# A change to a kernel

A Trainium2 kernel in Tile for eight cores. Each change is traced through the code before it is run; then its result is given, and at the end why.

## The inputs

From the reference program:

~~~python
D_MODEL = 1024
BATCH = 1
SEQ = 512
DEPTH = 1
D_CONV = D_MODEL
CONV_WIDTH = 3
HEAD_DIM = 64
N_HEADS = D_MODEL // HEAD_DIM
N_KV_HEADS = N_HEADS // 8
GROUP = N_HEADS // N_KV_HEADS
WINDOW = 128
BLOCK = 128
N_BUCKETS = 32
MAX_DISTANCE = 128
D_FF = 4 * D_MODEL
EPS = 1e-6
NEG_INF = -1e30
Q_COLS = N_HEADS * HEAD_DIM
KV_COLS = N_KV_HEADS * HEAD_DIM
IN_COLS = 3 * D_CONV + Q_COLS + 2 * KV_COLS + 2 * D_MODEL
SPLITS = (D_CONV, 2 * D_CONV, 3 * D_CONV,
          3 * D_CONV + Q_COLS,
          3 * D_CONV + Q_COLS + KV_COLS,
          3 * D_CONV + Q_COLS + 2 * KV_COLS,
          3 * D_CONV + Q_COLS + 2 * KV_COLS + D_MODEL)
kernel_name = "hybrid_conv_swa_gated_block"
_drawn_inputs = setup_float32
def setup_float32(seed: int = 0) -> dict:
    key = jax.random.key(0)
    ks = jax.random.split(key, 14)
    f32 = jnp.float32
    nrm = lambda k, shape, scale: jax.random.normal(k, shape, f32) * scale
    return {
        "x": nrm(ks[0], (BATCH, SEQ, D_MODEL), 1.0),
        "attn_norm_g": 1.0 + nrm(ks[1], (DEPTH, D_MODEL), 0.05),
        "w_in": nrm(ks[2], (DEPTH, D_MODEL, IN_COLS), D_MODEL ** -0.5),
        "conv_w": nrm(ks[3], (DEPTH, CONV_WIDTH, D_CONV), CONV_WIDTH ** -0.5),
        "w_conv_out": nrm(ks[4], (DEPTH, D_CONV, D_MODEL), D_CONV ** -0.5),
        "attn_sinks": nrm(ks[5], (DEPTH, N_HEADS), 0.5),
        "rel_bias": nrm(ks[6], (N_BUCKETS, N_HEADS), 0.5),
        "w_attn_out": nrm(ks[7], (DEPTH, Q_COLS, D_MODEL), Q_COLS ** -0.5),
        "w_o": nrm(ks[8], (DEPTH, D_MODEL, D_MODEL), D_MODEL ** -0.5),
        "mlp_norm_g": 1.0 + nrm(ks[9], (DEPTH, D_MODEL), 0.05),
        "w_up": nrm(ks[10], (DEPTH, D_MODEL, D_FF), D_MODEL ** -0.5),
        "w_down": nrm(ks[11], (DEPTH, D_FF, D_MODEL), D_FF ** -0.5),
        "final_norm_g": 1.0 + nrm(ks[12], (D_MODEL,), 0.05),
    }
def setup_float32(seed=0):
    import zlib
    import numpy as np
    out = dict(_drawn_inputs(seed))
    spreads = {}
    factors = {'attn_sinks': 8.0}
    for name, (base, spread) in spreads.items():
        noise = np.random.default_rng([zlib.crc32(name.encode()), seed]).standard_normal(out[name].shape)
        drawn = base * np.exp(spread * noise) if base else spread * noise
        out[name] = __import__('jax').numpy.asarray(drawn.astype(out[name].dtype))
    for name, factor in factors.items():
        out[name] = (out[name] * factor).astype(out[name].dtype)
    return out
def setup_inputs():
    return {k: jnp.asarray(v).astype(jnp.bfloat16) for k, v in setup_float32(0).items()}
~~~

## The kernel

This version passes the check below.

~~~python
import numpy as np
import ml_dtypes
import concourse.bass as bass
from concourse import mybir
BF = mybir.dt.bfloat16
F32 = mybir.dt.float32
ACT = mybir.ActivationFunctionType
ALU = mybir.AluOpType
EIGHT = ("core_a", "core_b", "hbm")
EPS = 1e-6
D = 1024
ORDER = """
sqD sqA sd dg CT TA cTE TB tA0 BP tA2 Xh0 CW tA3 warm1456 bpE cwE tA1 tab0 Xh1 Xh2 Xh3 brv TR snk g2h Qa0 KVa0
snkP KVa1 xlE KVb0 L_cbr Qb0 L_wux Qa1 Qc0 Qb1 KVc0 Qd0 KVd0 L_wuc KVb1 qA0 Qc1 BQ0 BQ1 kE0 KVc1 bqE1 KVd1
L_fold bqE0 VT1 S0 L_wga S1 kE1 VT0 vE1 Qd1 MX10 vE0 UX1 qA1 MX11 EX10 L_wco UX0 MX01 uxE1 EX11 MX00 L_wub
EX01 NR10 UC0 NR11 EX00 NR01 uxE0 L_wo NR00 PT10 PT01 S2 pe0 pE01 PT00 S3 pE10 L_wao PT11 UC1 pE00 pE11 c10
MX31 L_wgc AV0 c20 AV1 EX31 UB0 MX20 aE0 aE1 c30 Xa0 MX21 GA0 zE0 EX21 MX30 Xz0 UB1 Xq H_wup0 EX20 NR21 gaE0
pe1 EX30 GC0 NR31 c11 L_wup0 NR30 YA0 NR20 gcE0 c21 YC0 yaE0 PT31 PT21 ycE0 GC1 pE31 pE21 mx0 c31 Xm0 VT2 VT3
WR0 PT30 vE2 vE3 PT20 zE1 gcE1 GA1 pE30 Xz1 pE20 AV2 AV3 aE2 WO0 aE3 Xa1 gaE1 x1A0 YC1 Xx0 H_wup1 tab warm1080
ycE1 L_wup1 YA1 x1D0 Xo0 H_wdn0 U01 L_wdn0 yaE1 U00 rA01 mx1 L_wdn1 rD01 U02 rA00 xp0 rD00 U03 Xm1 H_sel rA02
rD02 XR0 rA03 L_sel xrA0 WR1 rD03 FN0 L_gf D0001 v0 D0000 xrD0 dE0001 D0010 dE0000 D0011 dE0010 WO1 dE0011
Xr000 Xr001 FR001 D0111 x1A1 FR000 FS000 Xx1 x1D1 dE0111 FS001 uA000 D0110 Xo1 uA001 FE00 w000 FF00 w001 D0101
sd00 fin001 D0100 fin000 dE0110 Xf00 xp1 U111 dE0101 Xr011 dE0100 U100 Xr010 FR010 U131 out00 U121 rA111 XR1
U110 rA121 rD111 xrA1 rD121 FS010 rA131 rA100 FN1 rD131 U120 uA010 rD100 rA110 w010 FR011 U130 rA120 v1 rD110
FS011 rD120 rA130 U101 xrD1 uA011 rD130 FE01 rA101 FF01 D1000 sd01 rD101 D1011 fin010 dE1000 D1010 w011 dE1011
fin011 D1001 Xf01 D1101 dE1010 dE1001 D1100 Xr101 dE1101 Xr100 D1110 dE1100 D1111 Xr110 dE1110 out01 FR100
FS100 dE1111 Xr111 FR101 FS101 uA100 Xs111 FR110 FS110 uA101 w100 FE10 uA110 FF10 w101 FR111 FS111 sd10 FT111
w110 FE11 fin101 warm566 fin100 uA111 Xf10 FF11 w111 sd11 fin111 fin110 Xf11 out10 Xf11b out11 out11b
""".split()
def input_shard_spec():
    return {
        "x": (None, EIGHT, None),
        "conv_w": (None, None, EIGHT),
        "w_conv_out": (None, None, EIGHT),
        "w_attn_out": (None, None, EIGHT),
        "w_o": (None, None, EIGHT),
        "w_up": (None, None, EIGHT),
        "w_down": (None, EIGHT, None),
        "mlp_norm_g": (None, EIGHT),
        "attn_sinks": (None, EIGHT),
        "rel_bias": (None, EIGHT),
    }
def _bucket(dist):
    n = np.maximum(dist, 0)
    ratio = np.log(np.maximum(n, 16).astype(np.float32) / 16) / np.log(128 / 16)
    large = np.minimum(16 + (ratio * 16).astype(np.int32), 31)
    return np.where(n < 16, n, large).astype(np.int32)
def _consts():
    bf = ml_dtypes.bfloat16
    cb = np.zeros((128, 384), np.float32)
    sel = np.zeros((128, 4, 192), np.float32)
    cb[:, 0:128] = np.eye(128)
    cb[:, 128:256] = np.eye(128)[::-1]
    cb[:, 256:384] = 2.0 * np.eye(128)
    for q in range(4):
        for a in range(128):
            sel[a, q, 64 + 4 * (a % 16) + q] = 1.0
    fold = np.zeros((128, 128), np.float32)
    for a in range(128):
        fold[a, a - a % 4 : a - a % 4 + 4] = 1.0
    oh = np.zeros((33, 384), np.float32)
    for m in range(384):
        dist = 255 - m
        if 0 <= dist < 128:
            oh[int(_bucket(np.array(dist))), m] = 1.0
        else:
            oh[32, m] = -1e30
    return cb.astype(bf), sel.astype(bf), fold, oh.astype(bf)
def kernel(tc, ins, outs):
    nc = tc.nc
    out = outs[0]
    G = [list(range(8))]
    cb_np, sel_np, fold_np, oh_np = _consts()
    cb_d = nc.inline_tensor(cb_np, name="cst_bf")
    sel_d = nc.inline_tensor(sel_np, name="cst_sel")
    fold_d = nc.inline_tensor(fold_np, name="cst_fold")
    oh_d = nc.inline_tensor(oh_np, name="cst_oh")
    from contextlib import ExitStack
    with ExitStack() as es:
        P = es.enter_context(tc.sbuf_pool(name="sb", bufs=1))
        PS = es.enter_context(tc.psum_pool(name="ps", bufs=7))
        PW = es.enter_context(tc.psum_pool(name="psw", bufs=1))
        def sb(shape, dt, name):
            return P.tile(shape, dt, name=name)
        def psum(shape, name):
            return PS.tile(shape, F32, name=name, tag="b")
        xs = sb([64, 1024], BF, "xs")
        cb = sb([128, 384], BF, "cb")
        sel = sb([128, 4, 192], BF, "sel")
        fold = sb([128, 128], F32, "fold")
        oh = sb([33, 384], BF, "oh")
        rb = sb([33, 2], BF, "rb")
        rows = sb([8, 128], BF, "rows")
        cwr = sb([3, 128], BF, "cwr")
        g2c = sb([128, 1], BF, "g2c")
        sink = sb([128, 2], BF, "sink")
        gf = sb([128, 256], BF, "gf")
        wkv = sb([128, 8, 128], BF, "wkv")
        wq, wub, wuc, wux, wgc, wga = [sb([128, 8, 128], BF, n) for n in ("wq", "wub", "wuc", "wux", "wgc", "wga")]
        wco, wao, wo = [sb([128, 8, 128], BF, n) for n in ("wco", "wao", "wo")]
        wup = sb([128, 8, 512], BF, "wup")
        wdn = sb([128, 4, 1024], BF, "wdn")
        hl = [sb([128, 128], BF, f"hl{n}") for n in range(4)]
        hg = [sb([128, 8, 128], BF, f"hg{n}") for n in range(4)]
        xl = sb([128, 512], BF, "xl")
        xr = sb([128, 8, 64], BF, "xr")
        zT = [sb([128, 256], BF, f"zT{j}") for j in range(2)]
        zg = [sb([128, 8, 256], BF, f"zg{j}") for j in range(2)]
        aT = [sb([128, 256], BF, f"aT{j}") for j in range(2)]
        ag = [sb([128, 8, 256], BF, f"ag{j}") for j in range(2)]
        mT = [sb([128, 256], BF, f"mT{j}") for j in range(2)]
        mg = [sb([128, 8, 256], BF, f"mg{j}") for j in range(2)]
        x1T = [sb([128, 256], BF, f"x1T{j}") for j in range(2)]
        x1s = [sb([128, 256], BF, f"x1s{j}") for j in range(2)]
        x1g = [sb([128, 8, 256], BF, f"x1g{j}") for j in range(2)]
        x1o = [sb([128, 8, 2, 16], BF, f"x1o{j}") for j in range(2)]
        part = [[[sb([128, 512], BF, f"part{j}{i}{h}") for h in range(2)] for i in range(2)] for j in range(2)]
        recv = [[[sb([128, 512], BF, f"recv{j}{i}{h}") for h in range(2)] for i in range(2)] for j in range(2)]
        fin = [[sb([128, 256], BF, f"fin{j}{i}") for i in range(2)] for j in range(2)]
        fing = [[sb([128, 8, 256], BF, f"fing{j}{i}") for i in range(2)] for j in range(2)]
        fing2 = sb([128, 8, 256], BF, "fing2")
        part2 = [sb([128, 256], BF, f"part2{c}") for c in range(2)]
        recv2 = [sb([128, 256], BF, f"recv2{c}") for c in range(2)]
        flat = lambda a: [t for b in a for t in (flat(b) if isinstance(b, list) else [b])]
        shared = hg + [xr] + zg + ag + mg + x1g + x1o + flat(recv) + flat(fing) + [fing2] + recv2
        cc = es.enter_context(tc.collective(replica_groups=G, shared_outs=[t[:] for t in shared], sems=29))
        sems = iter(cc.sems)
        es.enter_context(tc.manual_schedule())
        def bcast(dst, src, **kw):
            s = next(sems)
            inc = cc.remote_dma_broadcast_einops(dst[:], src[:], remote_sem=s, **kw)
            cc.wait_inc(s, inc, acquire=[dst[:]])
        AGP = dict(repeat="R (p k) f -> S (R p) k f", sizes=dict(k=8))
        win = ins["w_in"][0].rearrange("(k p) c -> p k c", p=128)
        SP, AC, PE, DV, PO = nc.sync, nc.scalar, nc.tensor, nc.vector, nc.gpsimd
        SP.dma_start(out=xs[:], in_=ins["x"][0])
        AC.dma_start(out=cb[:, 0:128], in_=cb_d[:, 0:128])
        AC.dma_start(out=oh[:], in_=oh_d[:, :])
        AC.dma_start(out=rb[0:32, :], in_=ins["rel_bias"][:, :])
        pid = SP.partition_id()
        kv = pid // 4
        PO.memset(rb[32:33, :], 1.0)
        PO.dma_start(out=rows[:], in_=ins["attn_norm_g"][0].rearrange("(k p) -> k p", p=128))
        PO.dma_start(out=cwr[:], in_=ins["conv_w"][0])
        PO.dma_start(out=g2c[:], in_=ins["mlp_norm_g"].rearrange("o p -> p o"))
        PO.dma_start(out=sink[:], in_=ins["attn_sinks"][0:1, :].to_broadcast([128, 2]))
        SP.dma_start(out=wkv[:, :, 0:64], in_=win[:, :, bass.ds(kv * 64 + 4096, 64)])
        SP.dma_start(out=wkv[:, :, 64:128], in_=win[:, :, bass.ds(kv * 64 + 4224, 64)])
        SP.dma_start(out=wq[:], in_=win[:, :, bass.ds(pid * 128 + 3072, 128)])
        ident = cb[:, 0:128]
        flip = cb[:, 128:256]
        ident2 = cb[:, 256:384]
        epst = sb([128, 1], F32, "epst")
        dmy = sb([128, 1], F32, "dmy")
        DV.memset(epst[:], EPS)
        AC.activation(out=dmy[:], in_=epst[:], func=ACT.Abs_reciprocal_sqrt)
        wm = sb([128, 512], BF, "wm")
        DV.memset(wm[:], 0.0)
        wps = PW.tile([128, 512], F32, name="wps")
        def warm(cols):
            while cols > 0:
                c = min(cols, 512)
                PE.matmul(wps[:, 0:c], lhsT=wm[:, 0:128], rhs=wm[:, 0:c], start=True, stop=True)
                cols -= c
        warm(8 * 512 + 256)
        qT = sb([128, 2, 512], BF, "qT")
        vt = sb([128, 4, 192], BF, "vt")
        DV.memset(qT[64:128, :, :], 0.0)
        DV.memset(vt[:], 0.0)
        pe = sb([128, 514], F32, "pe")
        PO.memset(pe[:, 0:2], 0.0)
        op, ps = {}, {}
        def stage(name):
            def deco(f):
                op[name] = f
                return f
            return deco
        junkA, junkD = [sb([128, 768], BF, f"junk{n}") for n in "AD"]
        junkF = sb([128, 256], F32, "junkF")
        kT = sb([128, 512], BF, "kT")
        sT = [[sb([128, 257], F32, f"sT{b}{h}") for h in range(2)] for b in range(4)]
        bias = [sb([128, 256], F32, f"bias{h}") for h in range(2)]
        sinkf = sb([128, 2], F32, "sinkf")
        brow = sb([2, 384], BF, "brow")
        brev = sb([128, 2, 256], BF, "brev")
        g1 = sb([128, 8], F32, "g1")
        cw = sb([128, 3], F32, "cw")
        g2h = sb([128, 1], F32, "g2h")
        def load(name, dst, src, first=None):
            @stage("L_" + name)
            def _():
                SP.dma_start(out=dst, in_=src)
            @stage("H_" + name)
            def _():
                PO.memset(first if first is not None else dst[:, 0, 0:1], 0.0)
        wcol = lambda o: win[:, :, bass.ds(pid * 128 + o, 128)]
        wupv = ins["w_up"][0].rearrange("(k p) c -> p k c", p=128)
        wdnv = ins["w_down"][0].rearrange("(k p) c -> p k c", p=128)
        load("cbr", cb[:, 128:], cb_d[:, 128:], first=cb[:, 128:129])
        load("wuc", wuc[:], wcol(1024))
        load("wux", wux[:], wcol(2048))
        load("wub", wub[:], wcol(0))
        load("wga", wga[:], wcol(5376))
        load("wgc", wgc[:], wcol(4352))
        load("wao", wao[:], ins["w_attn_out"][0].rearrange("(p k) c -> p k c", p=128))
        load("wco", wco[:], ins["w_conv_out"][0].rearrange("(p k) c -> p k c", p=128))
        load("wo", wo[:], ins["w_o"][0].rearrange("(p k) c -> p k c", p=128))
        load("fold", fold[:], fold_d[:, :], first=fold[:, 0:1])
        load("sel", sel[:], sel_d[:, :, :])
        load("gf", gf[:], ins["final_norm_g"].rearrange("(q f) -> q f", q=4).unsqueeze(0).to_broadcast([32, 4, 256]), first=gf[:, 0:1])
        load("wup0", wup[:, :, 0:256], wupv[:, :, 0:256], first=wup[:, 0, 0:1])
        load("wup1", wup[:, :, 256:512], wupv[:, :, 256:512], first=wup[:, 0, 256:257])
        load("wdn0", wdn[:, 0:2], wdnv[:, 0:2], first=wdn[:, 0, 0:1])
        load("wdn1", wdn[:, 2:4], wdnv[:, 2:4], first=wdn[:, 2, 0:1])
        @stage("BP")
        def _():
            ps["bp"] = psum([128, 512], "bp")
            PE.matmul(ps["bp"][0:2, 0:384], lhsT=rb[:, :], rhs=oh[:, :], start=True, stop=True)
        @stage("CT")
        def _():
            ps["cT"] = psum([128, 8], "cT_ps")
            PE.matmul(ps["cT"][:], lhsT=rows[:], rhs=cb[0:8, 0:8], start=True, stop=True)
        @stage("CW")
        def _():
            ps["cw"] = psum([128, 3], "cw_ps")
            PE.matmul(ps["cw"][:], lhsT=cwr[:], rhs=cb[0:3, 0:3], start=True, stop=True)
        @stage("cwE")
        def _():
            DV.tensor_copy(out=cw[:], in_=ps["cw"][:])
        @stage("bpE")
        def _():
            AC.copy(out=brow[:], in_=ps["bp"][0:2, 0:384])
        @stage("brv")
        def _():
            for h in range(2):
                a = brow[h : h + 1, :]
                if h == 1:
                    PO.memset(cb[:, 128:129], 0.0)
                PO.dma_start(out=brev[:, h, :], in_=bass.AP(a.tensor, a.offset, [[a.ap[0][0], 1], [1, 128], [1, 256]]))
        @stage("cTE")
        def _():
            DV.tensor_copy(out=g1[:], in_=ps["cT"][:])
        def bq(h):
            @stage(f"BQ{h}")
            def _():
                ps["bq", h] = psum([128, 256], "bq")
                PE.matmul(ps["bq", h][:], lhsT=flip, rhs=brev[:, h, :], start=True, stop=True)
            @stage(f"bqE{h}")
            def _():
                if h == 0:
                    AC.copy(out=bias[h][:], in_=ps["bq", h][:])
                else:
                    DV.tensor_copy(out=bias[h][:], in_=ps["bq", h][:])
        bq(0)
        bq(1)
        @stage("snk")
        def _():
            DV.tensor_copy(out=sinkf[:], in_=sink[:])
        @stage("snkP")
        def _():
            for b in range(4):
                for h in range(2):
                    PO.tensor_copy(out=sT[b][h][:, 256:257], in_=sink[:, h : h + 1])
        sa, sc, rs = [sb([64, 1], F32, n) for n in ("sa", "sc", "rs")]
        dg = sb([64, 64], BF, "dg")
        @stage("sqA")
        def _():
            AC.activation(out=junkA[0:64, 0:256], in_=xs[:, 0:256], func=ACT.Square, accum_out=sa[:])
        @stage("sqD")
        def _():
            DV.tensor_tensor_reduce(out=junkD[0:64, :], in0=xs[:, 256:], in1=xs[:, 256:], scale=1.0 / D, scalar=EPS, op0=ALU.mult, op1=ALU.add, accum_out=sc[:])
        @stage("sd")
        def _():
            AC.activation(out=rs[:], in_=sa[:], func=ACT.Abs_reciprocal_sqrt, scale=1.0 / D, bias=sc[:])
        @stage("dg")
        def _():
            DV.tensor_scalar(out=dg[:], in0=ident[0:64, 0:64], scalar1=rs[:], scalar2=None, op0=ALU.mult)
        def T(n):
            p = ps["T", n] = psum([128, 4, 64], f"tp{n}")
            for k in range(4):
                kk = 4 * n + k
                PE.matmul(p[:, k, :], lhsT=xs[:, kk * 128 : (kk + 1) * 128], rhs=dg[:], start=True, stop=True)
        op["TA"] = lambda: T(0)
        op["TB"] = lambda: T(1)
        def evac(c):
            src = lambda: ps["T", c // 2][:, 2 * (c % 2) : 2 * (c % 2) + 2, :]
            @stage(f"tA{c}")
            def _():
                if c < 2:
                    DV.tensor_tensor(out=hl[c][:].rearrange("p (k t) -> p k t", k=2), in0=src(), in1=g1[:, 2 * c : 2 * c + 2].unsqueeze(2).to_broadcast([128, 2, 64]), op=ALU.mult)
                else:
                    for k in range(2):
                        AC.activation(out=hl[c][:, 64 * k : 64 * k + 64], in_=src()[:, k, :], func=ACT.Copy, scale=g1[:, 2 * c + k : 2 * c + k + 1])
            op[f"Xh{c}"] = lambda: bcast(hg[c], hl[c], repeat="R p f -> S p R f")
        for c in range(4):
            evac(c)
        @stage("TR")
        def _():
            ps["TR"] = psum([128, 8, 64], "tr")
            for k in range(8):
                PE.matmul(ps["TR"][:, k, :], lhsT=xs[:, k * 128 : (k + 1) * 128], rhs=ident[0:64, 0:64], start=True, stop=True)
        @stage("xlE")
        def _():
            AC.copy(out=xl[:].rearrange("p (k t) -> p k t", k=8), in_=ps["TR"][:])
        op["Xq"] = lambda: bcast(xr, xl, rearrange="R p (S t) -> S p R t")
        def hx(k, j):
            return hg[k // 2][:].rearrange("p r (k t) -> p r k t", k=2)[:, 4 * j : 4 * j + 4, k % 2, :]
        def qkv(j):
            t = slice(256 * j, 256 * j + 256)
            def proj(n, w):
                def part(c):
                    @stage(f"{n}{'abcd'[c]}{j}")
                    def _():
                        if c == 0:
                            ps[n, j] = psum([128, 256], "kp" if n == "KV" else "qp")
                        for k in range(2 * c, 2 * c + 2):
                            PE.matmul(ps[n, j][:], lhsT=w[:, k, :], rhs=hx(k, j), start=k == 0, stop=k == 7)
                for c in range(4):
                    part(c)
            proj("KV", wkv)
            proj("Q", wq)
            @stage(f"kE{j}")
            def _():
                AC.copy(out=kT[:, t], in_=ps["KV", j][:])
            @stage(f"qA{j}")
            def _():
                for h in range(2):
                    AC.mul(out=qT[0:64, h, t], in_=ps["Q", j][64 * h : 64 * h + 64, :], mul=0.125)
        qkv(0)
        qkv(1)
        def block(b):
            t = slice(128 * b, 128 * b + 128)
            l = 0 if b > 0 else 128
            k0 = l // 128
            @stage(f"VT{b}")
            def _():
                p = ps["V", b] = psum([128, 64], "vp")
                PE.matmul(p[:], lhsT=kT[:, t], rhs=ident[:, 64:128], start=True, stop=True)
            @stage(f"vE{b}")
            def _():
                AC.copy(out=vt[:, b, 64:128], in_=ps["V", b][:])
            @stage(f"S{b}")
            def _():
                p = ps["S", b] = psum([128, 2, 256], "s")
                for h in range(2):
                    PE.matmul(p[:, h, l:], lhsT=qT[:, h, t], rhs=kT[:, 128 * (b - 1) + l : 128 * b + 128], start=True, stop=True)
            mx, nm, sm, rc = [[sb([128, 1], F32, f"{n}{b}{h}") for h in range(2)] for n in ("mx", "nm", "sm", "rc")]
            p_ = [sb([128, 257], BF, f"p{b}{h}") for h in range(2)]
            dgs = [sb([128, 128], BF, f"dgs{b}{h}") for h in range(2)]
            pT = [sb([128, 2, 128], BF, f"pT{b}{h}") for h in range(2)]
            def soft(h):
                @stage(f"MX{b}{h}")
                def _():
                    DV.tensor_tensor_reduce(out=sT[b][h][:, l:256], in0=ps["S", b][:, h, l:], in1=bias[h][:, l:], scale=1.0, scalar=sinkf[:, h : h + 1], op0=ALU.add, op1=ALU.max, accum_out=mx[h][:])
                    DV.tensor_scalar(out=nm[h][:], in0=mx[h][:], scalar1=-1.0, scalar2=None, op0=ALU.mult)
                @stage(f"EX{b}{h}")
                def _():
                    AC.activation(out=p_[h][:, l:], in_=sT[b][h][:, l:], func=ACT.Exp, bias=nm[h][:], accum_out=sm[h][:])
            soft(0)
            soft(1)
            def attn(h):
                @stage(f"NR{b}{h}")
                def _():
                    DV.reciprocal(out=rc[h][:], in_=sm[h][:])
                    DV.tensor_scalar(out=dgs[h][:], in0=ident, scalar1=rc[h][:], scalar2=None, op0=ALU.mult)
                @stage(f"PT{b}{h}")
                def _():
                    p = ps["PT", b, h] = psum([128, 2, 128], "pt")
                    for kt in range(k0, 2):
                        PE.matmul(p[:, kt, :], lhsT=p_[h][:, 128 * kt : 128 * kt + 128], rhs=dgs[h][:], start=True, stop=True)
                @stage(f"pE{b}{h}")
                def _():
                    (DV.tensor_copy if h == 0 else AC.copy)(out=pT[h][:, k0:, :], in_=ps["PT", b, h][:, k0:, :])
            attn(0)
            attn(1)
            @stage(f"AV{b}")
            def _():
                p = ps["AV", b] = psum([128, 128], "av")
                for h in range(2):
                    for kt in range(k0, 2):
                        PE.matmul(p[:], lhsT=vt[:, b - 1 + kt, 64 - 64 * h : 192 - 64 * h], rhs=pT[h][:, kt, :], start=h == 0 and kt == k0, stop=h == 1 and kt == 1)
            @stage(f"aE{b}")
            def _():
                AC.copy(out=aT[b // 2][:, 128 * (b % 2) : 128 * (b % 2) + 128], in_=ps["AV", b][:])
        for b in range(4):
            block(b)
        first = {f"{j}{i}": int(ORDER.index(f"uA{j}{i}1") < ORDER.index(f"uA{j}{i}0")) for j in range(2) for i in range(2)}
        def half(j):
            t = slice(256 * j, 256 * j + 256)
            def proj(name, w):
                @stage(f"{name}{j}")
                def _():
                    p = ps[name, j] = psum([128, 256], "pj")
                    for k in range(8):
                        PE.matmul(p[:], lhsT=w[:, k, :], rhs=hx(k, j), start=k == 0, stop=k == 7)
            op[f"Xa{j}"] = lambda: bcast(ag[j], aT[j], **AGP)
            proj("UC", wuc)
            proj("UX", wux)
            proj("UB", wub)
            ux = sb([128, 256], F32, f"ux{j}")
            t1 = sb([128, 256], F32, f"t1{j}")
            o = 256 * j
            @stage(f"uxE{j}")
            def _():
                AC.copy(out=ux[:], in_=ps["UX", j][:])
            @stage(f"pe{j}")
            def _():
                DV.tensor_tensor(out=pe[:, o + 2 : o + 258], in0=ps["UC", j][:], in1=ux[:], op=ALU.mult)
            @stage(f"c1{j}")
            def _():
                DV.tensor_scalar(out=t1[:], in0=pe[:, o + 2 : o + 258], scalar1=cw[:, 2:3], scalar2=None, op0=ALU.mult)
            @stage(f"c2{j}")
            def _():
                DV.scalar_tensor_tensor(out=t1[:], in0=pe[:, o + 1 : o + 257], scalar=cw[:, 1:2], in1=t1[:], op0=ALU.mult, op1=ALU.add)
            @stage(f"c3{j}")
            def _():
                DV.scalar_tensor_tensor(out=t1[:], in0=pe[:, o : o + 256], scalar=cw[:, 0:1], in1=t1[:], op0=ALU.mult, op1=ALU.add)
            @stage(f"zE{j}")
            def _():
                DV.tensor_tensor(out=zT[j][:], in0=ps["UB", j][:], in1=t1[:], op=ALU.mult)
            op[f"Xz{j}"] = lambda: bcast(zg[j], zT[j], **AGP)
            gt = [sb([128, 256], F32, f"gt{n}{j}") for n in range(2)]
            proj("GC", wgc)
            proj("GA", wga)
            @stage(f"gcE{j}")
            def _():
                AC.activation(out=gt[0][:], in_=ps["GC", j][:], func=ACT.Tanh, scale=0.5)
            @stage(f"gaE{j}")
            def _():
                AC.activation(out=gt[1][:], in_=ps["GA", j][:], func=ACT.Tanh, scale=0.5)
            m1, m2 = [sb([128, 256], F32, f"m{n}{j}") for n in (1, 2)]
            @stage(f"YA{j}")
            def _():
                p = ps["YA", j] = psum([128, 256], "ya")
                for k in range(8):
                    PE.matmul(p[:], lhsT=wao[:, k, :], rhs=ag[j][:, k, :], start=k == 0, stop=k == 7)
            @stage(f"yaE{j}")
            def _():
                DV.scalar_tensor_tensor(out=m2[:], in0=gt[1][:], scalar=1.0, in1=ps["YA", j][:], op0=ALU.add, op1=ALU.mult)
            @stage(f"YC{j}")
            def _():
                p = ps["YC", j] = psum([128, 256], "yc")
                for k in range(8):
                    PE.matmul(p[:], lhsT=wco[:, k, :], rhs=zg[j][:, k, :], start=k == 0, stop=k == 7)
            @stage(f"ycE{j}")
            def _():
                DV.scalar_tensor_tensor(out=m1[:], in0=gt[0][:], scalar=1.0, in1=ps["YC", j][:], op0=ALU.add, op1=ALU.mult)
            @stage(f"mx{j}")
            def _():
                DV.tensor_tensor(out=mT[j][:], in0=m1[:], in1=m2[:], op=ALU.add)
            op[f"Xm{j}"] = lambda: bcast(mg[j], mT[j], **AGP)
            @stage(f"WR{j}")
            def _():
                p = ps["WO", j] = psum([128, 256], "o")
                PE.matmul(p[:], lhsT=ident2, rhs=xr[:, 4 * j : 4 * j + 4, :], start=True, stop=False)
            @stage(f"WO{j}")
            def _():
                p = ps["WO", j]
                for k in range(8):
                    PE.matmul(p[:], lhsT=wo[:, k, :], rhs=mg[j][:, k, :], start=False, stop=k == 7)
            perm = lambda a: a[:].rearrange("p (i s t) -> p s i t", i=2, s=8)
            nat = lambda a: a[:].rearrange("p (s i t) -> p s i t", i=2, s=8)
            @stage(f"x1A{j}")
            def _():
                AC.activation(out=perm(x1s[j]), in_=nat(ps["WO", j]), func=ACT.Copy, scale=g2h[:])
            @stage(f"x1D{j}")
            def _():
                DV.tensor_scalar(out=perm(x1T[j]), in0=nat(ps["WO", j]), scalar1=0.5, scalar2=None, op0=ALU.mult)
            op[f"Xx{j}"] = lambda: bcast(x1g[j], x1s[j], repeat="R p f -> S p R f")
            op[f"Xo{j}"] = lambda: bcast(x1o[j], x1T[j], rearrange="R p (i S t) -> S p R i t", sizes=dict(i=2))
            ff = sb([128, 4, 256], BF, f"ff{j}")
            def up(m, i):
                n = f"{j}{m}" if i is None else f"{j}{m}{i}"
                tt = slice(0, 256) if i is None else slice(128 * i, 128 * i + 128)
                w = tt.stop - tt.start
                r = sb([128, w], F32, f"r{n}")
                @stage(f"U{n}")
                def _():
                    p = ps["U", j, m, i] = psum([128, w], "up")
                    for k in range(8):
                        PE.matmul(p[:], lhsT=wup[:, k, 128 * m : 128 * m + 128], rhs=x1g[j][:, k, tt], start=k == 0, stop=k == 7)
                @stage(f"rA{n}")
                def _():
                    AC.activation(out=r[:], in_=ps["U", j, m, i][:], func=ACT.Relu)
                @stage(f"rD{n}")
                def _():
                    DV.tensor_tensor(out=ff[:, m, tt], in0=ps["U", j, m, i][:], in1=r[:], op=ALU.mult)
            for m in range(4):
                for i in (None,) if j == 0 else (0, 1):
                    up(m, i)
            wdh = wdn[:].rearrange("p m (q h c) -> p m h q c", q=4, h=2)
            def down(i, h):
                def piece(c):
                    @stage(f"D{j}{i}{h}{c}")
                    def _():
                        p = ps["D", j, i, h, c] = psum([128, 256], "dn")
                        for m in range(4):
                            PE.matmul(p[:], lhsT=ff[:, m, 128 * i : 128 * i + 128], rhs=wdh[:, m, h, 2 * c : 2 * c + 2], start=m == 0, stop=m == 3)
                    @stage(f"dE{j}{i}{h}{c}")
                    def _():
                        dst = part2[c][:] if j and i and h else part[j][i][h][:, 256 * c : 256 * c + 256]
                        (DV.tensor_copy if c == 0 else AC.copy)(out=dst, in_=ps["D", j, i, h, c][:])
                piece(0)
                piece(1)
                RS = dict(rearrange="R (S t) d -> S (R t) d")
                if j and i and h:
                    op["Xr111"] = lambda: bcast(recv2[0], part2[0], **RS)
                    op["Xs111"] = lambda: bcast(recv2[1], part2[1], **RS)
                else:
                    op[f"Xr{j}{i}{h}"] = lambda: bcast(recv[j][i][h], part[j][i][h], **RS)
            for i in range(2):
                for h in range(2):
                    down(i, h)
            x1p = sb([128, 2, 128], BF, f"x1p{j}")
            x1r = sb([128, 256], BF, f"x1r{j}")
            s2 = sb([128, 1], F32, f"s2{j}")
            v = sb([128, 1], F32, f"v{j}")
            ve = sb([128, 1], F32, f"ve{j}")
            @stage(f"xp{j}")
            def _():
                for i in range(2):
                    src = x1o[j][:, :, i, :].rearrange("p (q h) t -> p h t q", h=2)
                    PO.tensor_copy(out=x1p[:, :, 64 * i : 64 * i + 64].rearrange("p h (t q) -> p h t q", q=4), in_=src)
            @stage(f"XR{j}")
            def _():
                p = ps["XR", j] = psum([128, 256], "xr")
                for h in range(2):
                    PE.matmul(p[:, 128 * h : 128 * h + 128], lhsT=x1p[:, h, :], rhs=ident, start=True, stop=True)
            @stage(f"xrA{j}")
            def _():
                AC.activation(out=junkF[:], in_=ps["XR", j][:], func=ACT.Square, accum_out=s2[:])
            @stage(f"FN{j}")
            def _():
                ps["FN", j] = psum([128, 1], "fn")
                PE.matmul(ps["FN", j][:], lhsT=fold[:], rhs=s2[:], start=True, stop=True)
            @stage(f"v{j}")
            def _():
                DV.tensor_scalar(out=v[:], in0=ps["FN", j][:], scalar1=1.0 / D, scalar2=EPS, op0=ALU.mult, op1=ALU.add)
                DV.tensor_scalar(out=ve[:], in0=v[:], scalar1=v[:], scalar2=EPS, op0=ALU.mult, op1=ALU.mult)
            @stage(f"xrD{j}")
            def _():
                DV.tensor_scalar(out=x1r[:], in0=ps["XR", j][:], scalar1=v[:], scalar2=None, op0=ALU.mult)
            def tail(i):
                c = f"{j}{i}"
                rows_i = slice(64 * i, 64 * i + 64)
                s3 = [sb([128, 1], F32, f"s3{c}{h}") for h in range(2)]
                sd = sb([128, 1], F32, f"sd{c}")
                wf = sb([128, 256], F32, f"wf{c}")
                def part_sum(h):
                    hs = slice(128 * h, 128 * h + 128)
                    @stage(f"FR{c}{h}")
                    def _():
                        p = ps["FS", j, i, h] = psum([128, 128], "fs")
                        PE.matmul(p[:], lhsT=ident, rhs=x1r[:, hs], start=True, stop=False)
                    def fs(qs, src):
                        for q in qs:
                            PE.matmul(ps["FS", j, i, h][:], lhsT=sel[:, q, 64 - 64 * i : 192 - 64 * i], rhs=src(q), start=False, stop=q == 3)
                    if j and i and h:
                        pick = lambda q: recv2[q // 2][:, 128 * (q % 2) : 128 * (q % 2) + 128]
                        op["FS111"] = lambda: fs((0, 1), pick)
                        op["FT111"] = lambda: fs((2, 3), pick)
                    else:
                        op[f"FS{c}{h}"] = lambda: fs(range(4), lambda q: recv[j][i][h][:, 128 * q : 128 * q + 128])
                    @stage(f"uA{c}{h}")
                    def _():
                        AC.activation(out=junkF[:, hs], in_=ps["FS", j, i, h][:], func=ACT.Square, accum_out=s3[h][:])
                    @stage(f"w{c}{h}")
                    def _():
                        DV.tensor_tensor(out=wf[rows_i, hs], in0=ps["FS", j, i, h][rows_i, :], in1=gf[rows_i, hs], op=ALU.mult)
                    @stage(f"fin{c}{h}")
                    def _():
                        if h == 0:
                            DV.tensor_scalar(out=fin[j][i][rows_i, hs], in0=wf[rows_i, hs], scalar1=sd[rows_i, :], scalar2=None, op0=ALU.mult)
                        else:
                            AC.activation(out=fin[j][i][rows_i, hs], in_=wf[rows_i, hs], func=ACT.Copy, scale=sd[rows_i, :])
                part_sum(0)
                part_sum(1)
                @stage(f"FE{c}")
                def _():
                    ps["FF", j, i] = psum([128, 1], "ff")
                    PE.matmul(ps["FF", j, i][:], lhsT=fold[:], rhs=s3[first[c]][:], start=True, stop=False)
                @stage(f"FF{c}")
                def _():
                    PE.matmul(ps["FF", j, i][:], lhsT=fold[:], rhs=s3[1 - first[c]][:], start=False, stop=True)
                @stage(f"sd{c}")
                def _():
                    AC.activation(out=sd[:], in_=ps["FF", j, i][:], func=ACT.Abs_reciprocal_sqrt, scale=1.0 / D, bias=ve[:])
                o = out[0, 256 * j : 256 * j + 256, :].rearrange("(s i t) (q f) -> i t q s f", s=8, i=2, q=4)[i].rearrange("t q s f -> (t q) s f")
                last = c == "11"
                def send(n, rr, eng):
                    g = fing[j][i] if not n else fing2
                    @stage(f"Xf{c}{n}")
                    def _():
                        bcast(g[rr], fin[j][i][rr], repeat="R p f -> S p R f")
                    @stage(f"out{c}{n}")
                    def _():
                        eng.dma_start(out=o[rr.start - 64 * i : rr.stop - 64 * i], in_=g[rr])
                if last:
                    send("", slice(64, 96), SP)
                    send("b", slice(96, 128), AC)
                else:
                    send("", rows_i, PO if c == "01" else SP)
            for i in range(2):
                tail(i)
        for j in range(2):
            half(j)
        @stage("tab0")
        def _():
            AC.activation(out=dmy[:], in_=epst[:], func=ACT.Exp)
        @stage("tab")
        def _():
            AC.activation(out=dmy[:], in_=epst[:], func=ACT.Abs_reciprocal_sqrt)
        @stage("g2h")
        def _():
            DV.tensor_scalar(out=g2h[:], in0=g2c[:], scalar1=0.5, scalar2=None, op0=ALU.mult)
        for name in ORDER:
            if name.startswith("warm"):
                warm(int(name[4:]))
            else:
                op.pop(name)()
        for name in op:
            assert name.startswith("H_"), name
~~~

## The check

Each version is built for the chip and then run in the instruction-level simulator with its race detector on. The run must end, and the outputs must be finite and agree with the reference within bounds. A version can fail by a data race, a semaphore race, a deadlock, NaN or inf, wrong values, a read of memory that it has not written, or a refusal by the build. The simulator fills memory that was never written with NaN and refuses most reads of bytes that still belong to an earlier tile. Tile gives a tile its slot at its first write; tiles of one tag take their slots in the order in which the code first writes them, while other ready work may be reordered; a deadlock over slots is found when the kernel is built.

## Change 1, to the kernel above

~~~diff
--- before.py
+++ after.py
@@ -10,22 +10,22 @@
 EPS = 1e-6
 D = 1024
 ORDER = """
-sqD sqA sd dg CT TA cTE TB tA0 BP tA2 Xh0 CW tA3 warm1456 bpE cwE tA1 tab0 Xh1 Xh2 Xh3 brv TR snk g2h Qa0 KVa0
-snkP KVa1 xlE KVb0 L_cbr Qb0 L_wux Qa1 Qc0 Qb1 KVc0 Qd0 KVd0 L_wuc KVb1 qA0 Qc1 BQ0 BQ1 kE0 KVc1 bqE1 KVd1
-L_fold bqE0 VT1 S0 L_wga S1 kE1 VT0 vE1 Qd1 MX10 vE0 UX1 qA1 MX11 EX10 L_wco UX0 MX01 uxE1 EX11 MX00 L_wub
-EX01 NR10 UC0 NR11 EX00 NR01 uxE0 L_wo NR00 PT10 PT01 S2 pe0 pE01 PT00 S3 pE10 L_wao PT11 UC1 pE00 pE11 c10
-MX31 L_wgc AV0 c20 AV1 EX31 UB0 MX20 aE0 aE1 c30 Xa0 MX21 GA0 zE0 EX21 MX30 Xz0 UB1 Xq H_wup0 EX20 NR21 gaE0
-pe1 EX30 GC0 NR31 c11 L_wup0 NR30 YA0 NR20 gcE0 c21 YC0 yaE0 PT31 PT21 ycE0 GC1 pE31 pE21 mx0 c31 Xm0 VT2 VT3
-WR0 PT30 vE2 vE3 PT20 zE1 gcE1 GA1 pE30 Xz1 pE20 AV2 AV3 aE2 WO0 aE3 Xa1 gaE1 x1A0 YC1 Xx0 H_wup1 tab warm1080
-ycE1 L_wup1 YA1 x1D0 Xo0 H_wdn0 U01 L_wdn0 yaE1 U00 rA01 mx1 L_wdn1 rD01 U02 rA00 xp0 rD00 U03 Xm1 H_sel rA02
-rD02 XR0 rA03 L_sel xrA0 WR1 rD03 FN0 L_gf D0001 v0 D0000 xrD0 dE0001 D0010 dE0000 D0011 dE0010 WO1 dE0011
-Xr000 Xr001 FR001 D0111 x1A1 FR000 FS000 Xx1 x1D1 dE0111 FS001 uA000 D0110 Xo1 uA001 FE00 w000 FF00 w001 D0101
-sd00 fin001 D0100 fin000 dE0110 Xf00 xp1 U111 dE0101 Xr011 dE0100 U100 Xr010 FR010 U131 out00 U121 rA111 XR1
-U110 rA121 rD111 xrA1 rD121 FS010 rA131 rA100 FN1 rD131 U120 uA010 rD100 rA110 w010 FR011 U130 rA120 v1 rD110
-FS011 rD120 rA130 U101 xrD1 uA011 rD130 FE01 rA101 FF01 D1000 sd01 rD101 D1011 fin010 dE1000 D1010 w011 dE1011
-fin011 D1001 Xf01 D1101 dE1010 dE1001 D1100 Xr101 dE1101 Xr100 D1110 dE1100 D1111 Xr110 dE1110 out01 FR100
-FS100 dE1111 Xr111 FR101 FS101 uA100 Xs111 FR110 FS110 uA101 w100 FE10 uA110 FF10 w101 FR111 FS111 sd10 FT111
-w110 FE11 fin101 warm566 fin100 uA111 Xf10 FF11 w111 sd11 fin111 fin110 Xf11 out10 Xf11b out11 out11b
+sqD sqA sd dg CT TA cTE TB tA0 BP tA3 Xh0 CW warm1763 bpE cwE tA1 tA2 Xh1 tab0 Xh2 Xh3 TR g2h brv Qa0 Qa1 KVa0
+L_cbr xlE KVa1 snk KVb1 L_wux snkP KVb0 KVc0 Qb1 KVc1 Qb0 L_wco KVd0 Qc0 kE0 Qd0 L_wuc Qc1 qA0 KVd1 BQ0 BQ1 S0
+bqE0 bqE1 S1 kE1 VT1 MX00 UX0 L_wub MX11 MX10 VT2 UX1 EX11 L_wup0 MX01 vE2 vE1 EX10 NR11 VT0 VT3 UC0 EX01 NR10
+vE3 uxE0 NR01 L_wao EX00 PT11 PT10 pe0 uxE1 PT01 Qd1 vE0 NR00 L_wgc UB1 c10 qA1 pE10 c20 pE01 PT00 pE11 S2
+pE00 L_wga UB0 c30 MX20 S3 zE0 AV1 MX31 AV0 UC1 Xz0 aE1 aE0 MX21 Xa0 EX20 Xq H_wo MX30 GC0 EX31 EX21 NR31 GA0
+EX30 NR20 pe1 gcE0 L_wo NR21 YC0 gaE0 c11 NR30 L_wup1 c21 YA0 ycE0 c31 PT21 L_fold PT30 yaE0 PT31 pE21 PT20
+GC1 mx0 pE20 pE31 Xm0 zE1 AV2 pE30 Xz1 gcE1 GA1 aE2 AV3 gaE1 WR0 WO0 aE3 Xa1 warm1206 x1A0 tab Xx0 YC1 x1D0
+Xo0 H_gf L_gf YA1 L_wdn0 ycE1 yaE1 U03 xp0 mx1 Xm1 H_wdn1 U01 rA03 L_wdn1 rD03 U00 rA01 XR0 U02 L_sel xrA0
+rD01 rA00 FN0 WR1 rA02 WO1 rD00 rD02 D0000 v0 x1A1 xrD0 D0010 Xx1 dE0000 D0001 dE0010 D0011 dE0001 x1D1 D0101
+Xr000 dE0011 FR000 D0110 Xr001 Xo1 dE0101 FR001 D0100 dE0110 FS000 xp1 FS001 uA000 D0111 uA001 dE0100 FE00
+w000 dE0111 FF00 Xr010 U110 w001 sd00 Xr011 FR011 fin000 FR010 U101 rA110 fin001 rD110 Xf00 FS010 rA101 FS011
+uA010 XR1 U130 uA011 w010 xrA1 FE01 rD101 out00 FF01 w011 U100 sd01 U120 fin010 rA100 fin011 U111 rD100 Xf01
+rA120 rA130 U121 rD120 rD130 D1010 rA121 D1011 rD121 rA111 dE1010 U131 rD111 dE1011 D1001 Xr101 rA131 D1000
+rD131 dE1001 FN1 D1100 dE1000 v1 Xr100 D1101 dE1100 D1110 dE1101 D1111 xrD1 Xr110 out01 dE1110 FR100 FS100
+dE1111 FR101 Xr111 FS101 uA100 Xs111 FR110 FS110 uA101 FR111 w100 FE10 FF10 uA110 FS111 FT111 sd10 w101 FE11
+uA111 warm326 fin100 fin101 FF11 w110 Xf10 w111 sd11 fin111 fin110 Xf11 out10 Xf11b out11 out11b
 """.split()
 def input_shard_spec():
     return {
@@ -546,6 +546,7 @@
                 s3 = [sb([128, 1], F32, f"s3{c}{h}") for h in range(2)]
                 sd = sb([128, 1], F32, f"sd{c}")
                 wf = sb([128, 256], F32, f"wf{c}")
+                uf = sb([128, 128], F32, f"uf{c}")
                 def part_sum(h):
                     hs = slice(128 * h, 128 * h + 128)
                     @stage(f"FR{c}{h}")
@@ -563,13 +564,18 @@
                         op[f"FS{c}{h}"] = lambda: fs(range(4), lambda q: recv[j][i][h][:, 128 * q : 128 * q + 128])
                     @stage(f"uA{c}{h}")
                     def _():
-                        AC.activation(out=junkF[:, hs], in_=ps["FS", j, i, h][:], func=ACT.Square, accum_out=s3[h][:])
+                        if h == 0:
+                            fs0 = ps["FS", j, i, h]
+                            DV.tensor_copy(out=uf[:], in_=fs0[:])
+                            DV.tensor_tensor_reduce(out=junkD[:, 0:128], in0=uf[:], in1=uf[:], scale=1.0, scalar=0.0, op0=ALU.mult, op1=ALU.add, accum_out=s3[h][:])
+                        else:
+                            AC.activation(out=junkF[:, hs], in_=ps["FS", j, i, h][:], func=ACT.Square, accum_out=s3[h][:])
                     @stage(f"w{c}{h}")
                     def _():
-                        DV.tensor_tensor(out=wf[rows_i, hs], in0=ps["FS", j, i, h][rows_i, :], in1=gf[rows_i, hs], op=ALU.mult)
+                        DV.tensor_tensor(out=wf[rows_i, hs], in0=(ps["FS", j, i, h] if h else uf)[rows_i, :], in1=gf[rows_i, hs], op=ALU.mult)
                     @stage(f"fin{c}{h}")
                     def _():
-                        if h == 0:
+                        if h == 0 or c != "11":
                             DV.tensor_scalar(out=fin[j][i][rows_i, hs], in0=wf[rows_i, hs], scalar1=sd[rows_i, :], scalar2=None, op0=ALU.mult)
                         else:
                             AC.activation(out=fin[j][i][rows_i, hs], in_=wf[rows_i, hs], func=ACT.Copy, scale=sd[rows_i, :])
~~~

### Trace

1. The diff, hunk by hunk.
- Hunk 1: `ORDER` is rewritten. It alters the issue order of all stages, the rotation of PSUM tag "b" (7 slots), the order of `next(sems)`, the `H_` memsets used (now `H_wo`, `H_gf`, `H_wdn1`), the warm sizes and `first[c]`.
- Hunk 2: new SBUF tile `uf{c}`, [128,128] F32, four of them.
- Hunk 3: `uA{c}0` moves to DVE: a copy of PSUM `FS` into `uf`, then a reduce into `junkD[:, 0:128]` and `s3[0]`. `w{c}0` reads `uf`. `fin{c}1` moves to DVE except for c = "11".

2. New code. `uf` adds 4 × 512 B = 2 KiB per partition; small growth.
- `tensor_copy(out=uf[:], in_=fs0[:])` has one PSUM input. `FR` wrote all 128 partitions with `start=True`.
- The reduce has two SBUF inputs, both starting at partition 0. `junkD` is [128,768], so the slice fits. `scalar=0.0` seeds a sum of squares, the same value as `Square` with `accum_out`.
- The copy and the reduce are neighbours on DVE with a read-after-write on tile `uf`, which Tile tracks.
- `w{c}0` needs `uA{c}0` first: uA000 < w000, uA010 < w010, uA100 < w100, uA110 < w110. All hold. With `rows_i` = 64:128, `uf` and `gf` both start at partition 64.
- `fin{c}1` on DVE: `wf`, `sd` and `fin` share `rows_i`. Legal operands throughout.

3. Is a stage missing or doubled? All 16 loads appear once: cbr, wux, wco, wuc, wub, wup0, wao, wgc, wga, wo, wup1, fold, gf, wdn0, wdn1, sel. Exchanges: Xh 4, Xq 1, Xa/Xz/Xm/Xx/Xo 10, Xr 8, Xs 1, Xf 5 = 29, equal to `sems=29`. The sixteen D/dE pieces, U00–U03 and eight U1 stages with rA/rD, and all tail stages are present.

4. Does a reader precede its writer, front part?
- tA0 < Xh0, tA1 < Xh1, tA2 < Xh2, tA3 < Xh3; cTE precedes all tA. brv (memset of `cb[:, 128:129]`) < L_cbr < BQ0, so `flip` is intact.
- Qa0 Qb0 Qc0 Qd0 < qA0; Qd1 < qA1 < S2. S0 needs kE0, qA0. S1 reads `kT[:, 0:256]`, also kE0. VT1, VT0 follow kE0; VT2, VT3 follow kE1.
- MX00 follows bqE0, snk; snkP precedes every EX. Each block runs MX, EX, NR, PT, pE in order (EX00 < NR00 < PT00 < pE00; EX30 < NR30 < PT30 < pE30). AV1 needs vE0, vE1, pE10, pE11; AV2 needs pE20, pE21; AV3 needs pE30, pE31. All precede.
- Each load precedes its matmul, including L_fold < FN0 and L_sel < FS000. c31 reads `pe[:, 256:512]`, after pe0 and pe1. Xq < WR0, H_wo < L_wo.

5. Back part.
- rD03, rD01, rD00, rD02 < D0000. xp0 XR0 xrA0 FN0 v0 xrD0 < FR000. Xr000 follows dE0000, dE0001; Xr001 follows dE0010, dE0011; Xr010 follows dE0100, dE0101; Xr011 follows dE0110, dE0111.
- D1010 (i = 0) needs rD100, rD110, rD120, rD130, all earlier. D1100 needs rD101, rD121, rD111, rD131, all earlier.
- xp1, XR1, xrA1, FN1, v1, xrD1 < FR100. Xr111 follows dE1110, Xs111 follows dE1111; FS111 < FT111 < uA111.
- `first` is 0 for all c: FE follows uA·0, FF follows uA·1; FE11 sits after uA110 and before uA111, FF11 after it. sd precedes fin, fin precedes Xf. No early read found.

6. Do the 7 slots of "b" deadlock? Each allocation needs one earlier tile whose readers do not depend on later PE work. Live tiles, with those whose last reader is already issued removed:
- CT, TA, TB, BP, CW: freed by tA2. TR (xlE), Q0, Q1, KV0, KV1: 5, TR frees. kE0 and qA0 free KV0, Q0: {Q1, KV1}.
- BQ0 BQ1 S0 → 5; bqE → {Q1, KV1, S0}; S1; kE1 → {Q1, S0, S1}; V1 4; UX0 5; MX11, MX10 free S1 → 4; V2 5; UX1 6; MX01, vE2, vE1 → {Q1, UX0, UX1}; V0, V3, UC0 → 6; vE3, uxE0 → {Q1, UX1, V0, UC0}; PT11, PT10 → 6; pe0, uxE1 → 4; PT01 5; vE0 → {Q1, PT11, PT10, PT01}; UB1 5; qA1, pE10, pE01 → {PT11, UB1}.
- PT00, S2, pE's → {UB1, S2}; UB0, S3 4; zE0 3; AV1, AV0, UC1 6; aE's 4; MX21 → {UB1, S3, UC1}; MX30; GC0, GA0 4; pe1, gcE0, gaE0; YC0, YA0, freed; PT21 PT30 PT31 PT20 GC1 with UB1 peak at 5 to 6; then at most 3 through WO0.

7. Slots, back part.
- WO0 lives to x1D0. YC1, YA1 free. U03, U01, rD03, U00, XR0, U02 → {U01, U00, XR0, U02}; rD01; FN0, WO1 → 5; rD00, rD02 → {XR0, FN0, WO1}; D0000; v0, xrD0 → {WO1, D0000}; D0010, D0001, D0011 rotate to at most 4; x1D1.
- D0101, FS000, D0110, FS001 with D0011 and D0101 freed: 3; D0100 4. FS000 now frees at uA000; FS001 at w001. FF00, U110, FS011, FS010, U101 → at most 5; XR1, U130 → {U101, FS011, XR1, U130} after uA010; FF01 5, rD101, w011 → 3.
- XR1 lives until xrD1, U130 until rD130. U100 4; sd01 3; U120, U111 5; rD100 4; U121 5; rD120, rD130 → {XR1, U111, U121}; D1010, D1011 5; U131, D1001, D1000, FN1, D1100 stay at or below 5. The tail peaks at FS101, FS110, FS111, FF10, FF11: 5.
- The peak is 6. If slots rotated strictly, UB1 (held to zE1, which needs c31 ← pe1 ← UC1) would block the seventh allocation after it, UC1: PT00, S2, UB0, S3, AV1, AV0, UC1. Allocation draws from a free pool, and the passing order holds Q1 across far more than seven allocations until Qd1, so strict rotation is excluded.

8. Bank conflicts: `FS·0` is now read by DVE only; `FS·1` by ACT (uA) and DVE (w), one tile, serialised by Tile. The Trainium skill, "PSUM — Partial Sum Buffer", states that two engines on one bank and quadrant collide even on reads; live tiles hold separate banks. `junkF` and `junkD` overwrites are tracked tile accesses.

9. Exchanges: each `bcast` takes its own semaphore and `wait_inc` acquires `dst`; no shared buffer is written more than once, and all eight cores draw semaphores in the same order. The internals of `remote_dma_broadcast_einops` are not printed.

10. Forecast. No early read, no slot cycle and no illegal operand was found. The riskiest new access is `w{c}0` reading `uf[rows_i, :]`, closed by `DV.tensor_copy(out=uf[:], in_=fs0[:])` in `uA{c}0`, issued earlier in all four tails. The version is expected to pass.

Verdict before the run: it passes the check (chance of passing: 85 in 100).

### Result

The version passed the check.

## Why change 1 passed

A near version was refused by the build:

~~~text
AssertionError: custom_op TENSOR_TENSOR_REDUCE: in0 and in1 are both PSUM; copy one to SBUF first
~~~

From that version to this one (the hunks that bear on the fault; one other is left out):

~~~diff
--- before.py
+++ after.py
@@ -547,4 +547,5 @@
                 sd = sb([128, 1], F32, f"sd{c}")
                 wf = sb([128, 256], F32, f"wf{c}")
+                uf = sb([128, 128], F32, f"uf{c}")
                 def part_sum(h):
                     hs = slice(128 * h, 128 * h + 128)
@@ -566,10 +567,11 @@
                         if h == 0:
                             fs0 = ps["FS", j, i, h]
-                            DV.tensor_tensor_reduce(out=junkD[:, 0:128], in0=fs0[:], in1=fs0[:], scale=1.0, scalar=0.0, op0=ALU.mult, op1=ALU.add, accum_out=s3[h][:])
+                            DV.tensor_copy(out=uf[:], in_=fs0[:])
+                            DV.tensor_tensor_reduce(out=junkD[:, 0:128], in0=uf[:], in1=uf[:], scale=1.0, scalar=0.0, op0=ALU.mult, op1=ALU.add, accum_out=s3[h][:])
                         else:
                             AC.activation(out=junkF[:, hs], in_=ps["FS", j, i, h][:], func=ACT.Square, accum_out=s3[h][:])
                     @stage(f"w{c}{h}")
                     def _():
-                        DV.tensor_tensor(out=wf[rows_i, hs], in0=ps["FS", j, i, h][rows_i, :], in1=gf[rows_i, hs], op=ALU.mult)
+                        DV.tensor_tensor(out=wf[rows_i, hs], in0=(ps["FS", j, i, h] if h else uf)[rows_i, :], in1=gf[rows_i, hs], op=ALU.mult)
                     @stage(f"fin{c}{h}")
                     def _():
~~~

The most fragile place is the new DVE sum of squares in `uA{c}0`, which squares the PSUM tile `ps["FS", j, i, h]`. The line that keeps it legal is `DV.tensor_copy(out=uf[:], in_=fs0[:])`: it has one PSUM input, and the reduce after it takes `in0=uf[:], in1=uf[:]`, both in SBUF. The near version lacks the copy and the tile `uf`, and passes `in0=fs0[:], in1=fs0[:]`; the build refused it with "in0 and in1 are both PSUM; copy one to SBUF first".

The rule is in that message and in the Trainium skill, "PSUM — Partial Sum Buffer": a VectorE instruction may take at most one tensor input from PSUM, and given two, trn2 reads the second as zeros with no error. On a chip the sum for `h == 0` would then likely come out 0 (not run).

The copy adds one dependency between stages: `w{c}0` now reads `uf[rows_i, :]`, so `uA{c}0` must be issued first. It is, in all four tails: uA000 before w000, uA010 before w010, uA100 before w100, uA110 before w110. The copy fills all 128 partitions. The pass settles the build and the simulator's check only.

The trace in hindsight. The forecast was right. Step 2 decided it: the copy has one PSUM input, the reduce two SBUF inputs, and each `uA{c}0` precedes `w{c}0`.

Step 7 is false twice. "The passing order holds Q1 across far more than seven allocations until Qd1" is wrong: in the earlier order only six lie between Qa1 and Qd1 (BQ0, BQ1, VT1, S0, S1, VT0), so Q1 there did not exclude strict rotation. It is the new order that has sixteen. "The tail peaks at FS101, FS110, FS111, FF10, FF11: 5" is also wrong: uA110, sd10 and w101 free FS110, FF10 and FS101 before FE11 allocates FF11, so the tail peaks at 4, at FE10.

Two smaller slips did not affect the forecast. Step 1 says the new order alters `first[c]`, but it is 0 for all four tails in both orders. Step 6 counts TR together with KV1 as 5 live tiles, but xlE is issued before KVa1, so the count there is 4.

Steps 7 and 9 rested on unprinted builder behaviour: free-pool slot choice and the broadcast internals. The pass settles both for this order: no slot deadlock, no race reported.

To carry over. When a square-and-sum of a PSUM tile moves from ScalarE to a two-input VectorE instruction, check that at most one tensor input lies in PSUM. If an SBUF copy is added for that, check that it is issued before every reader redirected to it.
